# A change to a kernel

A Trainium2 kernel in raw Bass. Each change is traced through the code before it is run; then its result is given, and at the end why.

## The inputs

From the reference program:

~~~python
D_MODEL = 1024
BATCH = 1
SEQ = 1024
DEPTH = 1
DEC_BATCH = 8
DEC_SEQ = 8
PAST_LEN = 4096
PAGE_SIZE = 128
HEAD_DIM = 64
MIX_WIDTH = D_MODEL
RWKV_WIDTH = MIX_WIDTH // 2
ATTN_WIDTH = MIX_WIDTH - RWKV_WIDTH
RWKV_HEADS = RWKV_WIDTH // HEAD_DIM
ATTN_HEADS = ATTN_WIDTH // HEAD_DIM
DECAY_LORA = 32
AAA_LORA = 32
GATE_LORA = 96
RWKV_PROJ = 3 * RWKV_WIDTH + DECAY_LORA + AAA_LORA + GATE_LORA
IN_PROJ = RWKV_PROJ + 3 * ATTN_WIDTH
DILATED = ((128, 1), (512, 4), (2048, 16))
WIN_MAX = 2048
ROPE_THETA = 10000.0
N_GROUPS = 4
EXPERTS_PER_GROUP = 8
N_EXPERTS = N_GROUPS * EXPERTS_PER_GROUP
TOP_K_INNER = 2
EXPERT_FF = 256
PLE_DIM = 256
RMS_EPS = 1e-6
LNX_EPS = 1e-5 * HEAD_DIM
NEG_INF = -1e30
kernel_name = 'hymba_rwkv7_dilated_hmoe_step'
~~~

The reference program's inputs, by name, type and shape:

~~~text
x_prompt: float32 [1, 1024, 1024]
x_sample: float32 [8, 8, 1024]
cache_k_win: float32 [1, 8, 2048, 8, 64]
cache_v_win: float32 [1, 8, 2048, 8, 64]
state_wkv: float32 [1, 8, 8, 64, 64]
state_shift: float32 [1, 8, 1696]
p_prompt: float32 [1, 1, 1024, 256]
p_sample: float32 [1, 8, 8, 256]
norm_mix: float32 [1, 1024]
w_in: float32 [1, 1024, 3232]
mu_shift: float32 [1, 1696]
decay_w0: float32 [1, 512]
decay_w2: float32 [1, 32, 512]
iclr_a0: float32 [1, 512]
iclr_a2: float32 [1, 32, 512]
gate_g2: float32 [1, 96, 512]
k_k: float32 [1, 512]
k_a: float32 [1, 512]
r_k: float32 [1, 8, 64]
lnx_w: float32 [1, 512]
lnx_b: float32 [1, 512]
attn_out_norm: float32 [1, 512]
w_out: float32 [1, 1024, 1024]
norm_ffn: float32 [1, 1024]
router_group_w: float32 [1, 1024, 4]
router_group_b: float32 [1, 4]
router_expert_w: float32 [1, 1024, 32]
router_expert_b: float32 [1, 32]
expert_w_gate: float32 [1, 32, 1024, 256]
expert_w_up: float32 [1, 32, 1024, 256]
expert_w_down: float32 [1, 32, 256, 1024]
norm_ple: float32 [1, 1024]
ple_gate_w: float32 [1, 1024, 1024]
ple_proj: float32 [1, 256, 1024]
norm_final: float32 [1024]
~~~

## The kernel

This version passes the check below. Parts that the changes do not touch are left out, as marked.

~~~python
import numpy as np
import concourse.bass as bass
from concourse import mybir
from contextlib import ExitStack
D = 1024
KD = D // 128
S = 1024
NB, NT = 8, 8
TS = NB * NT
T = S + TS
CW = 64
NC = S // CW
NCH = NC + 1
H, E = 8, 64
RW = H * E
J = H // 2
LORA = 160
RP = 3 * RW + LORA
IP = RP + 3 * RW
TT = 9
CHUNKS = [(0, 352), (352, 352), (704, 384)]
# ... lines 22 to 52 left out
def raw_out(act, bank, n, raw, rows=128):
# ... lines 54 to 60 left out
def inputs(nc, g):
    with ExitStack() as ctx:
        sb = lambda n, s: ctx.enter_context(nc.sbuf_tensor(n, s, f32))
        sem = g.sems["inputs"].__getitem__
        bank = g.bank
# ... lines 66 to 70 left out
        edge, ends = g.edges[:, 3 * J:3 * J + 2, :], g.ends[:, 3 * J:3 * J + 2, :]
        rows = (128, 32)
        x_in = [sem(f"x{i}") for i in range(6)]
        squared, summed, meaned, rooted, normed, w_in, done, evac, tail, tail_evac, first, mixed, mixed_b, params = (
            sem(n) for n in NAMES["inputs"][6:])
        with nc.Block() as block:
# ... lines 77 to 100 left out
            def _(act):
                def squares(n, ks):
# ... lines 103 to 218 left out
def rwkv(nc, g):
    with ExitStack() as ctx:
        sb = lambda n, s: ctx.enter_context(nc.sbuf_tensor(n, s, f32))
# ... lines 222 to 238 left out
        st, w0t = sb("st", [128, 2, E]), sb("w0t", [128, E])
# ... lines 240 to 243 left out
        bank = g.bank
# ... lines 245 to 250 left out
        sn = flat(wt[:, :, :])[:, 0:NB * E].rearrange("p (b e) -> p b e", b=NB)
        yT, cen, squares = kk, flat(xb[:, :, :]), tmp
# ... lines 253 to 262 left out
        PER = {"z": 10, "x": 10, "t": 8}
# ... lines 264 to 266 left out
        turned_piece = lambda n: (SUBS[n][0], min(SUBS[n][1], NC - SUBS[n][0]))
# ... lines 268 to 275 left out
        at = {z: x for x, z in enumerate(SLOTS)}
        hs = lambda hh: slice(64 * hh, 64 * hh + 64)
        qs = lambda hh, c: hs(hh if c % 2 == 0 else 1 - hh)
# ... lines 279 to 284 stand in the diff
        def jobs(j):
# ... lines 286 to 304 left out
        s = g.sems["rwkv"] | g.sems["early"]
# ... lines 306 to 311 left out
        with nc.Block() as block:
            @block.sync
            def _(sp):
# ... lines 315 to 329 left out
                load_wg(0)
# ... lines 331 to 348 stand in the diff
                        next_w3("r", jn)
# ... lines 350 to 352 left out
                    if jn == J - 1:
                        for q in "rkv":
                            sp.wait_ge(s[q + "_mm"], 3 * J)
# ... lines 356 to 365 stand in the diff
            @block.tensor
            def _(pe):
# ... lines 368 to 372 left out
                def spread(of, out, part):
                    for tt in range(4 * part, min(4 * part + 4, TT)):
                        n = rows_of(tt)
                        for h in range(2):
                            mm = pe.matmul(out[E * h:E * h + E, 128 * (tt % 4):128 * (tt % 4) + n],
# ... lines 378 to 385 left out
                def job(j, q, n, rows=range(KD)):
# ... lines 387 to 391 left out
                    if rows[0] == 0 and i >= 3:
                        qb, nb, pb = todo[i - 3]
                        if pb is None:
                            pe.wait_ge(s["t_ev"], nb + 1)
                        else:
                            pe.wait_ge(s[qb + "_ev"], 3 * pb + nb + 1)
                    elif rows[0] == 0 and j == J:
                        pe.wait_ge(s["t_ev"], 6)
# ... lines 400 to 410 left out
                def attention_part(h):
# ... lines 412 to 416 left out
                    if h == 0:
                        pe.wait_ge(g.qkv_in, 16)
                        pe.wait_ge(s["b_xev"], PER["x"] * J)
                        pe.wait_ge(s["b_tev"], PER["t"] * J)
                    if kd == 0 and at_ >= 3:
                        qb, nb, pb = todo[at_ - 3]
                        if pb is None:
                            pe.wait_ge(s["t_ev"], 3 * (qb == "h") + nb + 1)
# ... lines 425 to 427 left out
                    if kd == KD - 1:
                        mm.then_inc(s["t_mm"], 1)
                def slot(j, x):
# ... lines 431 to 470 left out
                    elif z[0] == "bonus":
                        a, w = CHUNKS[z[1]]
                        pe.wait_ge(s["a_rkr"], j + 1)
                        mm = pe.matmul(out[:, 0:w], g.headones[:, :], tmp[:, a:a + w], start=True, stop=True)
                    elif z[0] == "gm":
                        pe.wait_ge(s["a_bk"], j + 1)
# ... lines 477 to 485 left out
                    elif z[0] == "v":
                        pe.wait_ge(s["a_v"], j + 1)
# ... lines 488 to 515 left out
                def between(j):
                    jn, jp = after(j), before(j)
                    ahead, behind = jn is not None, jp is not None
# ... lines 519 to 526 left out
                    if 0 <= j < J:
                        pe.wait_ge(s["b_xev"], PER["x"] * (j + 1))
                        pe.wait_ge(s["b_tev"], PER["t"] * (j + 1))
                        pe.wait_ge(s["v_ev"], 3 * j + 3)
                    if ahead and j <= 0:
# ... lines 532 to 534 left out
                    for n in range(3):
                        if ahead and n:
# ... lines 537 to 549 stand in the diff
                        group(3 + n)
                        if behind and n == 3:
                            pe.wait_ge(s["d_sq"], 3 * jp + 3)
                            head_sums(squares, bank[3]).then_inc(s["d_var"], 1)
                    if behind:
                        pe.wait_ge(s["d_rec"], jp + 1)
                        for part in range(3):
                            spread(stat, bank[NORM_SPREAD[part]], part).then_inc(s["d_bc"], 1)
                    for n in range(6):
                        if ahead:
                            job(j, "r", n // 2, halves[n % 2])
                        if behind and n == 1:
# ... lines 562 to 564 left out
                        if ahead and n == 1:
                            pe.wait_ge(s["a_sq"], jn + 1)
                            if behind:
                                pe.wait_ge(s["d_bcx"], 3 * jp + 1)
                            head_sums(tmp, bank[7]).then_inc(s["a_ss"], 1)
                        if ahead and n == 3:
                            pe.wait_ge(s["a_rec"], jn + 1)
                            if behind:
                                pe.wait_ge(s["d_bcx"], 3 * jp + 3)
                            for part in range(3):
                                spread(kstat, bank[KEY_SPREAD[part]], part).then_inc(s["a_nb"], 1)
# ... lines 576 to 580 left out
                def products_am(j):
                    pe.wait_ge(s["a_k"], j + 1)
# ... lines 583 to 595 left out
                def inverse_part(j, h):
# ... lines 597 to 600 left out
                    elif kind == "z":
                        pe.wait_ge(s["b_tev"], PER["t"] * j + 2 * (lv - 1) + sub + 1)
                    elif kind == "x":
                        if lv == 0:
                            pe.wait_ge(s["b_initx"], 2 * j + sub + 1)
                        pe.wait_ge(s["b_zev"], PER["z"] * j + 2 * lv + sub + 1)
                    else:
                        pe.wait_ge(s["b_xev"], PER["x"] * j + 2 * lv + sub + 1)
# ... lines 609 to 624 left out
                def step_u(j, c):
# ... lines 626 to 628 left out
                    if c < NC:
                        pe.wait_ge(s["c_sev"], (NC + 1) * j + c + 1)
# ... lines 631 to 635 left out
                    mm.then_inc(s["c_u"], 1)
# ... lines 637 to 639 left out
                    if c == 8:
                        pe.wait_ge(s["c_yev"], 2 * j + 1)
                    if c == NC:
                        pe.wait_ge(s["c_sev"], (NC + 1) * (j + 1))
                    for hh in range(2):
                        if c < NC:
                            pe.matmul(yout(c, hh), st[hs(hh), c % 2, :], query[hs(hh), c, :], start=True, stop=False)
                        else:
                            pe.matmul(yout(c, hh), g.ident[hs(hh), hs(hh)], w0s[hs(hh), 1, :, :], start=True, stop=False)
                def step_state(j, c):
                    pe.wait_ge(s["c_uev"], NCH * j + c + 1)
                    pe.wait_ge(s["c_uev1"], NCH * j + c + 1)
                    if c < NC:
                        for hh in range(2):
                            mm = pe.matmul(bank[2][hs(hh), SC], bkt[:, c, hh, :], uv[:, c, hh, :], start=False, stop=True)
                        mm.then_inc(s["c_s"], 1)
# ... lines 656 to 661 stand in the diff
                    def parts(n):
                        for h in todo[:n]:
# ... lines 664 to 675 left out
                    pe.wait_ge(s["a_query"], jp + 1)
# ... lines 677 to 679 left out
                    for c in range(NCH):
                        step_u(jp, c)
                        parts(1)
                        if j < J - 1 and c == 14:
                            pe.wait_ge(s["b_xev"], PER["x"] * (j + 1))
                            pe.wait_ge(s["b_tev"], PER["t"] * (j + 1))
# ... lines 686 to 698 left out
                        if j == J and c < 7:
                            attention_part(3 * KD + 2 * c + 1)
# ... lines 701 to 706 stand in the diff
                        mm = pe.matmul(bank[3][hs(hh), :], bkt[:, NC, hh, :], uvm[:, hh, :, :], start=True, stop=True)
                    mm.then_inc(s["c_s"], 1)
                pe.wait_ge(s["ready"], 1)
# ... lines 710 to 714 left out
            def _(act):
                def shift_out(j, q, n, b):
                    a, w = CHUNKS[n]
# ... lines 718 to 726 left out
                def attention_out(m):
                    i, n = m // 3, m % 3
                    a, w = CHUNKS[n]
                    act.wait_ge(s["t_mm"], m + 1)
                    act.activation((g.qr, g.kr)[i][:, a:a + w], bank[job_bank(J - 1, "qh"[i], n)][:, 0:w], ACT.Copy).then_inc(s["t_ev"], 1)
                def between(j):
                    jn, jp = after(j), before(j)
                    ahead, behind, own = jn is not None, jp is not None, 0 <= j < J
# ... lines 735 to 742 left out
                    def side(z):
# ... lines 744 to 746 left out
                        if z[0] == "start":
                            end = act.activation(w0s[:, :, :, :].rearrange("p a b t -> p b a t"),
                                                 b[:, 0:128].rearrange("p (b a t) -> p b a t", b=NB, a=2), ACT.Copy)
                        elif z[0] == "turn":
                            end = act.activation(w0t[:, :], b[:, 0:E], ACT.Copy)
                        elif z[0] in ("bk", "v"):
                            c0, c1 = 4 * z[1], min(4 * z[1] + 4, NCH)
                            if z[0] == "bk":
                                end = act.activation(bkt[:, c0:c1, :, :].rearrange("p c h e -> p (c h e)"), b[:, 0:128 * (c1 - c0)], ACT.Copy)
                            else:
                                for i in range(min(2, c1 - c0)):
                                    to = uv[64:128, c0 + i:c1:2, :, :].rearrange("p c h e -> p c (h e)")
                                    end = act.activation(to, b[64 * i:64 * i + 64, 0:128 * to.shape[1]].rearrange("p (c x) -> p c x", x=128), ACT.Copy)
# ... lines 760 to 766 stand in the diff
                        act.wait_ge(s["a_ar1"], j + 1)
                        act.activation(query[:, :, :], ar[:, :, 1, :], ACT.Copy).then_inc(s["a_query"], 1)
                    if ahead:
# ... lines 770 to 772 left out
                    if ahead and jn:
                        act.wait_ge(s["a_v"], jn)
                        act.wait_ge(s["a_rkr"], jn)
                        out("k", 0)
                    if ahead:
# ... lines 778 to 781 left out
                    if j == J - 1:
                        act.wait_ge(s["a_rkr"], J)
# ... lines 784 to 794 stand in the diff
                    if ahead and not jn:
# ... lines 796 to 798 left out
                    if ahead:
                        act.wait_ge(s["a_cum"], jn + 1)
                        act.activation(gain_before[:, :], cumb[:, :], ACT.Exp, scale=-LOGC)
                        out("k", 1)
                    if behind:
                        act.wait_ge(s["d_eps"], jp + 1)
                        act.activation(stat[:, :], stat[:, :], ACT.Sqrt).then_inc(s["d_root"], 1)
# ... lines 806 to 808 left out
                    if ahead:
# ... lines 810 to 812 left out
                        act.activation(gain[:, :], cum[:, :], ACT.Exp, scale=-LOGC).then_inc(s["a_exp"], 1)
                        act.wait_ge(s["a_kk"], jn + 1)
                        act.activation(tmp[:, :], kk[:, :], ACT.Square).then_inc(s["a_sq"], 1)
# ... lines 816 to 822 left out
                    if ahead:
                        act.wait_ge(s["a_max"], jn + 1)
                        act.activation(kstat[:, :], kstat[:, :], ACT.Sqrt).then_inc(s["a_root"], 1)
# ... lines 826 to 877 left out
            def _(dve):
# ... lines 879 to 890 left out
                        dve.tensor_copy(g.ends[:, J * KIND[q] + j, :], raw[:, S::NT + 1]).then_inc(s["ends"], 1)
# ... lines 892 to 902 left out
                    dve.tensor_tensor(cumb[:, :], cum[:, :], lw[:, :], ALU.subtract).then_inc(s["a_cum"], 1)
# ... lines 904 to 914 left out
                def between(j):
                    jn, jp = after(j), before(j)
                    ahead, behind, own = jn is not None, jp is not None, 0 <= j < J
# ... lines 918 to 960 left out
                        dve.tensor_scalar(stat[0:64, 16:18], bank[3][0:64, 16:18], 1.0 / E, LNX_EPS, ALU.mult, ALU.add).then_inc(s["d_eps"], 1)
# ... lines 962 to 971 left out
                    if behind:
                        for n, (a, w) in enumerate(SPANS):
                            dve.wait_ge(s["d_bc"], 3 * jp + n + 1)
                            dve.scalar_tensor_tensor(out=cen[:, a:a + w], in0=cen[:, a:a + w], scalar=param("lnx_w", jp),
                                                     in1=bank[NORM_SPREAD[n]][:, 0:w], op0=ALU.mult, op1=ALU.mult).then_inc(s["d_bcx"], 1)
# ... lines 977 to 980 left out
                    if behind:
                        dve.drain()
                        for n, (a, w) in enumerate(CHUNKS):
                            dve.wait_ge(s["g_mm"], 3 * jp + n + 1)
                            dve.tensor_tensor(cen[:, a:a + w], cen[:, a:a + w], bank[job_bank(j, "g", n)][:, 0:w], ALU.mult).then_inc(s["g_ev"], 1)
                    if ahead:
                        dve.wait_ge(s["a_ss"], jn + 1)
                        dve.tensor_scalar(kstat[:, 0:16], bank[7][:, 0:16], 1e-24, None, ALU.max)
                        dve.tensor_scalar(kstat[0:64, 16:18], bank[7][0:64, 16:18], 1e-24, None, ALU.max).then_inc(s["a_max"], 1)
# ... lines 990 to 992 left out
                    if ahead:
                        dve.wait_ge(s["a_root"], jn + 1)
                        dve.reciprocal(kstat[:, :], kstat[:, :]).then_inc(s["a_rec"], 1)
                    if own:
                        pairs(3)
                    if ahead:
                        for n, (a, w) in enumerate(SPANS):
                            dve.wait_ge(s["a_nb"], 3 * jn + n + 1)
                            dve.tensor_tensor(kk[:, a:a + w], kk[:, a:a + w], bank[KEY_SPREAD[n]][:, 0:w], ALU.mult).then_inc(s["a_nbx"], 1)
# ... lines 1002 to 1010 left out
                    if ahead:
                        if own:
                            wait_made(dve, j, at[("v", 4)])
                            dve.wait_ge(s["a_query"], j + 1)
                        dve.drain()
                        dve.wait_ge(s["a_exp"], jn + 1)
                        dve.scalar_tensor_tensor(out=ar[:, :, 0, :], in0=c3(kk[:, :]), scalar=-1.0, in1=c3(gain_before[:, :]), op0=ALU.mult, op1=ALU.mult)
                        dve.tensor_tensor(bk[:, :, 0, :], c3(tmp[:, :]), c3(gain_inv[:, :]), ALU.mult).then_inc(s["a_k"], 1)
                        dve.tensor_tensor(bk[:, :, 1, :], c3(k[:, :]), c3(gain_inv[:, :]), ALU.mult).then_inc(s["a_bk"], 1)
# ... lines 1020 to 1022 left out
                        dve.tensor_tensor(ar[:, :, 1, :], c3(r[:, :]), c3(gain[:, :]), ALU.mult).then_inc(s["a_ar1"], 1)
                        dve.scalar_tensor_tensor(out=tmp[:, :], in0=r[:, :], scalar=param("r_k", jn), in1=k[:, :], op0=ALU.mult, op1=ALU.mult).then_inc(s["a_rkr"], 1)
                        shift_in(jn, "v", 0)
                        shift_in(jn, "v", 1)
                def first_parts(j):
                    cs = lambda sub: slice(8 * sub, 8 * sub + 8)
                    x = xa[j % 2]
                    for sub in range(2):
# ... lines 1031 to 1033 left out
                        dve.tensor_tensor(x[:, cs(sub), :], b3(bank[MB[sub]], 8), br(g.m_level[:, 0, :], 8), ALU.mult)
                        dve.tensor_tensor(alow[:, cs(sub), :], b3(bank[EB[sub]], 8), br(g.m_low[:, 0, :], 8), ALU.mult)
# ... lines 1036 to 1042 stand in the diff
                    for sub in range(2):
                        dve.tensor_tensor(xb[:, cs(sub), :], xb[:, cs(sub), :], br(g.m_eye[:, :], 8), ALU.add).then_inc(s["b_initx"], 1)
                def inverse_out(j, h):
                    sub, lv, kind = h % 2, level(h), kind_of(h)
                    ev, od = b3(bank[EB[sub]], 4), b3(bank[OB[sub]], 4)
                    dve.wait_ge(s["b_" + kind], PER[kind] * j + 2 * lv + sub + 1)
# ... lines 1049 to 1060 left out
                def inverse_and_steps(j):
                    jp = before(j)
                    todo = list(range(PARTS)) if j < J else []
                    def parts(n):
                        for h in todo[:n]:
                            inverse_out(j, h)
# ... lines 1067 to 1073 stand in the diff
                        shift_in(j, "v", 2).then_inc(s["a_v"], 1)
                    if jp is None:
                        parts(PARTS)
                        return
                    for c in range(NCH):
                        dve.wait_ge(s["c_u"], NCH * jp + c + 1)
                        dve.tensor_copy(uv[0:64, c, 1, :], bank[1][0:64, 0:E]).then_inc(s["c_uev1"], 1)
                        parts(1)
                        if c < NC:
                            dve.wait_ge(s["c_s"], (NC + 1) * jp + c + 1)
                            dve.tensor_scalar(st[:, (c + 1) % 2, :], bank[2][:, SC], chunk_gain[:, jp % 2, c:c + 1], None, ALU.mult).then_inc(s["c_sev"], 1)
                        parts(1)
                    dve.drain()
                    dve.wait_ge(s["c_uev"], NCH * (jp + 1))
                    dve.wait_ge(s["c_y"], NCH * (jp + 1))
# ... lines 1089 to 1091 left out
                    last.then_inc(s["c_um"], 1)
                    dve.wait_ge(s["c_s"], (NC + 1) * (jp + 1))
                    dve.tensor_tensor(sn[:, :, :], bank[3][:, :].rearrange("p (b e) -> p b e", b=NB), s0[jp % 2][:, :, :], ALU.add)
                    dve.drain()
                    dve.tensor_tensor(sn[:, :, :], sn[:, :, :], seq_gain[:, jp % 2, :].unsqueeze(2).broadcast_to([128, NB, E]), ALU.mult).then_inc(s["d_in"], 1)
# ... lines 1097 to 1101 left out
                dve.memset(raw_r[:, 0:1], 0.0).then_inc(s["ready"], 1)
# ... lines 1103 to 1107 left out
SCALE = E ** -0.5
NSEL = 1280
KB = NSEL // 128
def attention(nc, g):
# ... lines 1112 to 1119 stand in the diff
        qr, kr = g.qr[:, 0:T], g.kr
        vt = sb("vt", [128, TT, 128])
# ... lines 1122 to 1133 left out
        s = g.sems["attention"]
# ... lines 1135 to 1137 left out
        TURNS = [(0, 4), (4, 4), (8, 3)]
# ... lines 1139 to 1152 left out
        for x, z in enumerate(slots):
# ... lines 1154 to 1158 left out
        def wait_slot_read(pe, j, x):
            pe.wait_ge(free[x % 2], uses(x % 2) * j + x // 2 + 1)
# ... lines 1161 to 1168 stand in the diff
                for j in range(J):
                    sp.wait_ge(s["q_done"], 2 * j + 2)
                    sp.dma_start(g.o_kT[128 * j:128 * j + 128, :], kr[:, :]).then_inc(s["q_outs"], 16)
                    sp.wait_ge(s["v_ev"], 3 * j + 3)
                    sp.dma_start(g.o_v[0:S, :].rearrange("(t p) c -> p t c", p=128)[:, :, 128 * j:128 * j + 128], vt[:, 0:8, :]).then_inc(s["q_outs"], 16)
                    sp.dma_start(g.o_v[S:T, 128 * j:128 * j + 128], vt[0:64, 8, :]).then_inc(s["q_outs"], 16)
                    sp.wait_ge(s["d_scored"], j + 1)
                    sp.dma_start(g.cache[:, :], g.d_vcj[j]).then_inc(s["vc_in"], 16)
                    if j + 1 < J:
                        sp.wait_ge(s["v_mm"], 3 * j + 3)
                        sp.dma_start(w3[:, :, :, :], g.d_wqkv[j + 1]).then_inc(s["q_w"], 16)
# ... lines 1180 to 1196 stand in the diff
                pool.drain()
                pool.memset(qd[:, :, :, :], 0.0).then_inc(s["zeroed"], 1)
                g.clear(pool, "feed_forward")
            @block.tensor
            def _(pe):
                def project(j):
                    if j:
                        pe.wait_ge(s["q_w"], 16 * j)
                    else:
                        pe.wait_ge(g.qkv_in, 16)
                    for i in range(2 if j else 0):
                        for n, (a, w) in enumerate(CHUNKS):
                            if i and n:
                                pe.wait_ge(free[n - 1], uses(n - 1) * j)
                            for k in range(KD):
# ... lines 1212 to 1218 stand in the diff
                                if j:
                                    pe.wait_ge(s["q_ev"], 6 * (j - 1) + 3 * n + c + 1)
                                pe.matmul(bank[QK[n][c]][:, 0:w], rot[:, :], (qr, kr)[n][:, a:a + w], start=True, stop=True).then_inc(s["q_rot"], 1)
# ... lines 1222 to 1401 left out
            def _(dve):
# ... lines 1403 to 1463 left out
                def decode_pick(j):
# ... lines 1465 to 1467 left out
                    dve.wait_ge(s["d_valued"], j + 1)
# ... lines 1469 to 1479 stand in the diff
                    for i in range(8):
# ... lines 1481 to 1500 left out
G, EPG, NE, FF = 4, 8, 32, 256
# ... lines 1502 to 1506 left out
NW, NX = 4, 3
# ... lines 1508 to 1510 left out
TURNS = [(e,) for e in range(SINGLES - 4 * len(PAIRED))]
# ... lines 1512 to 1514 left out
IN_TURN = [e for places in TURNS for e in places]
load_of = {e: n for n, e in enumerate(IN_TURN)}
turn_of = lambda e: next(u for u, places in enumerate(TURNS) if e in places)
# ... lines 1518 to 1520 left out
WSIZE = 2 * KD * FF + 2 * D
def rows_of(t):
    return min(128, T - 128 * t)
def split_weights(x):
    gate, up, down = x[:, 0:KD * FF], x[:, KD * FF:2 * KD * FF], x[:, 2 * KD * FF:WSIZE]
# ... lines 1526 to 1539 left out
def feed_forward(nc, g):
    with ExitStack() as ctx:
        sb = lambda n, s, d=f32: ctx.enter_context(nc.sbuf_tensor(n, s, d))
        bank = g.bank
# ... lines 1544 to 1584 left out
        s = g.sems["feed_forward"]
        kept, w_in, wd_in, xg_in = ([s[f"{n}{i}"] for i in range(m)] for n, m in (("kept", 3), ("w", NW), ("wd", NW), ("x", NX)))
        LOADS = ((gain, g.d_ffn_gain), (wr, g.d_wr), (br, g.d_br), (upper, g.d_upper), (iota, g.d_iota),
                 (w4, g.d_w4), (w32, g.d_w32), (fixed, g.d_fixed), (i32t, g.d_i32t), (valid, g.d_valid), (tokv, g.d_tokv), (pad_a, g.d_pad_a))
        with nc.Block() as block:
            @block.sync
            def _(sp):
                for dst, src in LOADS:
                    if dst is i32t:
                        sp.wait_ge(s["summed"], 1)
                    sp.dma_start(dst, src).then_inc(s["consts"], 16)
# ... lines 1596 to 1598 left out
                for t in range(TT):
                    sp.wait_ge(s["xnorm"], t + 1)
                    sp.dma_start(g.xn[128 * t:128 * t + 128, :], xn[:, t % 3, :]).then_inc(kept[t % 3], 16)
# ... lines 1602 to 1608 left out
                for u in range(turn_of(IN_TURN[NE - NW - 1]) + 2):
                    for m in (load_of[e] + NW for e in TURNS[u]):
                        if m < NE:
                            which = sp.value_load(order[0:1, IN_TURN[m]:IN_TURN[m] + 1], min_val=0, max_val=NE - 1)
                            sp.wait_ge(s["up"], u + 1)
                            load_chosen_up(sp, g, weights[m % NW], which, w_in[m % NW])
                    for m in (load_of[e] + NW for e in TURNS[u - 1] if u):
                        if m < NE:
# ... lines 1617 to 1624 stand in the diff
                pool.memset(g.h[64:128, TT - 1, :], 0.0).then_inc(s["zeroed"], 1)
                for i in range(3):
                    pool.wait_ge(kept[i], 16 * len(range(i, TT, 3)))
                pool.wait_ge(s["idx"], 1)
                for u, places in enumerate(TURNS):
                    if u == next(n for n, places in enumerate(TURNS) if max(places) >= NW):
# ... lines 1631 to 1633 left out
                    for i, e in enumerate(places):
# ... lines 1635 to 1638 left out
            def _(pe):
                def project(t):
                    r = rows_of(t)
                    for part, rows in ((0, g.rwT), (1, g.attT)):
# ... lines 1643 to 1651 left out
                        for i in range(2):
                            if t:
                                pe.wait_ge(s["evicted"], 4 * (t - 1) + 2 * part + i + 1)
                            for k in range(J):
                                if t == 0 and i == 0:
                                    if part == 0:
                                        if k == 0:
                                            pe.wait_ge(g.rw_in, 32)
                                        pe.wait_ge(g.wo_in[k], 16)
                                    else:
                                        pe.wait_ge(s["gained"], k + 1)
                                mm = pe.matmul(bank[2 * part + i][:, :], rows[:, k, 128 * t:128 * t + 128], wo[:, J * part + k, 512 * i:512 * i + 512],
                                               start=(k == 0), stop=(k == J - 1))
# ... lines 1665 to 1714 left out
                def up(u):
# ... lines 1716 to 1739 left out
                def down(u):
# ... lines 1741 to 2056 left out
def later_passes(nc, g):
    with ExitStack() as ctx:
        sb = lambda n, s, d=f32: ctx.enter_context(nc.sbuf_tensor(n, s, d))
        bank = g.bank
# ... lines 2061 to 2183 left out
def finish(nc, g):
    with ExitStack() as ctx:
        sb = lambda n, s: ctx.enter_context(nc.sbuf_tensor(n, s, f32))
        sem = g.sems["finish"].__getitem__
        bank = g.bank
# ... lines 2189 to 2318 left out
CACHE_POSITIONS = [x for x in range(1536) if x % 16 < 8] + list(range(1536, 2048))
def masks():
# ... lines 2321 to 2336 left out
    rot = np.zeros((128, 128))
# ... lines 2338 to 2342 left out
    count = log_count(np.arange(128)[:, None] + (S - 128) - np.arange(S)[None, :])
    r = np.arange(128)
    mcache = log_count(2048 + (r % NT)[:, None] - np.array(CACHE_POSITIONS)[None, :])
    token = NT * (r // 16) + r % NT
    own = np.arange(TS)[None, :]
    mnew = np.where(token[:, None] // NT == own // NT, log_count(token[:, None] % NT - own % NT), -8e30)
# ... lines 2349 to 2356 left out
    return dict(routing, mcache=f(mcache), mnew=f(mnew), own_tok=f(token[:, None] == own), own_half=f(own_half), cos=f(np.cos(ang)), sin=f(np.sin(ang)), rot=f(rot), count=f(count), m_low=f(low), m_level=f(level), m_pair=f(pair), m_seq=f(mseq), m_eye=f(two(s == t)),
                keep=f(np.broadcast_to(keep, (128, T))), ones=f(np.ones((128, 128))), headones=f(p // E == q // E), ident=f(p == q),
                center=f((p == q) - (p // E == q // E) / E), headsel=f(p // E == np.arange(2)[None, :]))
def lay_out(i):
# ... lines 2361 to 2383 left out
    return dict(masks(), kcj=kcj, wqkv=wqkv, wrkv=wrkv, x=x, wout=c(a["w_out"][0]), ffn_gain=over(a["norm_ffn"][0]), final_gain=over(a["norm_final"]),
# ... lines 2385 to 2388 left out
                edges=c(edges), stT=c(a["state_wkv"][0].transpose(1, 3, 0, 2).reshape(RW, NB * E)))
OUTS = dict(ends=(128, 3 * J + 2, 1 + NB), pwkv=(RW, E), swkv=(RW, NB * E), kT=(RW, T), v=(T, RW), y=(T, D))
NAMES = dict(
# ... lines 2392 to 2402 stand in the diff
    feed_forward="summed meaned rooted gained projected evicted added zeroed squared f_meaned f_rooted consts xnorm turned evac logits lev "
                 "p_in shifted exped counted ranked placed found idx ordered p_done p_out "
                 "x_turned xev up silu gated h_turned h down yev stored0 stored1 kept0 kept1 kept2 w0 w1 w2 w3 wd0 wd1 wd2 wd3 x0 x1 x2",
    later_passes="tok_in zero_in scat idx_in x_in turned xev up silu h down yev stored w0 w1 rows combined y0 y1",
    finish="gain_in combined squared meaned rooted normed turned evac gates sigd updated y_squared y_meaned y_rooted y_ready outs y0 y1 y2 y3")
NAMES = {stage: names.split() for stage, names in NAMES.items()}
class Parts:
    def __init__(self):
        self.sems, self.held = {}, {}
    def take(self, nc, stage):
        self.held[stage] = ExitStack()
        self.sems[stage] = {n: self.held[stage].enter_context(nc.semaphore(f"{stage}_{n}")) for n in NAMES[stage]}
# ... lines 2415 to 2417 left out
    def clear(self, pool, *stages):
        for stage in stages:
            for semaphore in self.sems[stage].values():
                pool.sem_clear(semaphore)
def build(nc, g):
    with ExitStack() as ctx:
        sb = lambda n, s, d=f32: ctx.enter_context(nc.sbuf_tensor(n, s, d))
        g.bank = [ctx.enter_context(nc.psum_tensor(f"bank{i}", [128, 512], f32)) for i in range(8)]
        for stage in ("early", "kept", "inputs", "rwkv"):
# ... lines 2427 to 2432 stand in the diff
            def _(pool):
# ... lines 2434 to 2437 left out
        g.xn = nc.dram_tensor("xn_rows", (TT * 128, D), f32, kind="Internal").ap()
        g.rw = nc.dram_tensor("rw_rows", (RW, T), f32, kind="Internal").ap()
        g.yb = nc.dram_tensor("y_rows", (sum(CAPS), D), f32, kind="Internal").ap()
        g.yb2 = nc.dram_tensor("y_rows_later", (NE * CAP, D), f32, kind="Internal").ap()
        g.h = sb("h", [128, TT, D])
        g.ss = sb("ss", [128, TT])
        with ExitStack() as mix:
            sm = lambda n, s, d=f32: mix.enter_context(nc.sbuf_tensor(n, s, d))
# ... lines 2446 to 2451 stand in the diff
                g.constants = [(g.ident[:, :], g.d_ident)]
                g.headones, g.center, g.headsel = se("headones", [128, 128]), se("center", [128, 128]), se("headsel", [128, 2])
                g.m_low, g.m_level, g.m_pair = se("m_low", [128, 2, CW]), se("m_level", [128, 7, CW]), se("m_pair", [128, 2, 128])
                g.m_seq, g.m_eye, g.keep = se("m_seq", [128, NB]), se("m_eye", [128, CW]), se("keep", [128, T])
                g.constants += [(g.headones[:, :], g.d_headones), (g.center[:, :], g.d_center), (g.headsel[:, :], g.d_headsel), (g.m_low[:, :, :], g.d_m_low), (g.m_level[:, :, :], g.d_m_level),
                                (g.m_pair[:, :, :], g.d_m_pair), (g.m_seq[:, :], g.d_m_seq), (g.m_eye[:, :], g.d_m_eye), (g.keep[:, :], g.d_keep)]
                g.ends, g.edges = se("ends", [128, 3 * J + 2, 1 + NB]), se("edges", [128, 3 * J + 2, NB])
# ... lines 2459 to 2487 left out
def kernel(**inputs):
# ... lines 2489 to 2499 left out
    ends = np.asarray(r["out_ends"]).transpose(1, 0, 2).reshape(-1, 1 + NB)[:RP]
# ... lines 2501 to 2508 left out
~~~

## The check

Each version is built for the chip and then run in the instruction-level simulator with its race detector on. The run must end, and the outputs must be finite and agree with the reference within bounds. A version can fail by a data race, a semaphore race, a deadlock, NaN or inf, wrong values, a read of memory that it has not written, or a refusal by the build. The simulator fills memory that was never written with NaN and refuses most reads of bytes that still belong to an earlier tile. The race detector takes semaphore waits and drains, with what follows from them, as order. Queue order serves between TensorE's matmuls and transposes, except in the row-tile case below; on another engine it does not order a compute instruction's write after an earlier compute instruction's read, whatever the distance. It also counts as data races, when nothing orders them, two engines on one PSUM bank and 32-partition quadrant, reads included; two matmuls from different row tiles of one tiling mode into one bank and quadrant; and two Pool instructions in which different Q7 cores both read or both write the same 16 partitions, the cores being counted from each operand's start partition. A wait on an engine's compute instruction covers its earlier compute instructions. Most reads of SBUF or PSUM bytes last written under another tensor's name are refused, padding included.

## Change 1, to the kernel above

~~~diff
--- before.py
+++ after.py
@@ -279,6 +279,7 @@
         both = lambda x: x.rearrange("p a t -> p (a t)")
         SC = slice(448, 512)
         CENTER, NORM_SPREAD, KEY_SPREAD = (7, 2, 3), (7, 2, 3), (2, 3, 7)
+        center_bank = lambda j, n: bank[0 if j == J - 1 and n == 2 else CENTER[n]]
         param = lambda name, j: g.prm[:, PC[name] + j:PC[name] + j + 1]
         before = lambda j: j - 1 if j >= 1 else None
         after = lambda j: j + 1 if j + 1 < J else None
@@ -331,18 +332,26 @@
                 load_wg(1)
                 for j in range(-1, J + 1):
                     jn, jp = after(j), before(j)
+                    if j == J:
+                        sp.wait_ge(s["a_rkr"], J)
+                        sp.wait_ge(s["b_xev"], PER["x"] * J)
+                        sp.wait_ge(s["b_tev"], PER["t"] * J)
+                        sp.dma_start(g.cos, g.d_cos).then_inc(g.turn_in, 16)
+                        sp.dma_start(g.sin, g.d_sin).then_inc(g.turn_in, 16)
+                        sp.wait_ge(s["c_sev"], (NC + 1) * (J - 1) + NB + 4)
+                        sp.dma_start(g.rot, g.d_rot).then_inc(g.turn_in, 16)
                     if jp is not None:
                         sp.wait_ge(s["c_sev"], (NC + 1) * (jp + 1))
-                        sp.dma_start(g.o_pwkv[128 * jp:128 * jp + 128, :], st[:, NC % 2, :]).then_inc(s["c_outs"], 16)
+                        sp.dma_start(g.o_pwkv[128 * jp:128 * jp + 128, :], st[:, NC % 2, :]).then_inc(g.c_outs, 16)
                         sp.wait_ge(s["d_in"], jp + 1)
-                        sp.dma_start(g.o_swkv[128 * jp:128 * jp + 128, :], sn[:, :, :].rearrange("p b v -> p (b v)")).then_inc(s["c_outs"], 16)
+                        sp.dma_start(g.o_swkv[128 * jp:128 * jp + 128, :], sn[:, :, :].rearrange("p b v -> p (b v)")).then_inc(g.c_outs, 16)
                         if jp + 2 < J:
                             load_s0(jp + 2)
                     if jn is not None:
                         next_w3("k", jn)
                     if jp is not None:
                         sp.wait_ge(s["g_ev"], 3 * jp + 3)
-                        sp.dma_start(g.rw[128 * jp:128 * jp + 128, :], cen).then_inc(s["rw_out"], 16)
+                        sp.dma_start(g.rw[128 * jp:128 * jp + 128, :], cen).then_inc(g.rw_out, 16)
                         if jp + 2 < J:
                             load_wg(jp + 2)
                     if jn is not None:
@@ -356,10 +365,7 @@
                         sp.dma_start(g.w3[:, :], g.d_wqkv[0].rearrange("p k i c -> p (k i c)")).then_inc(g.qkv_in, 16)
                     if jn == J - 1:
                         sp.wait_ge(s["ends"], 3 * J)
-                        sp.dma_start(g.o_ends, g.ends[:, :, :]).then_inc(s["out_ends"], 16)
-                sp.wait_ge(s["out_ends"], 16)
-                sp.wait_ge(s["c_outs"], 32 * J)
-                sp.wait_ge(s["rw_out"], 16 * J)
+                        sp.dma_start(g.o_ends, g.ends[:, :, :]).then_inc(g.out_ends, 16)
             @block.gpsimd
             def _(pool):
                 g.clear(pool, "attention")
@@ -537,13 +543,8 @@
                             job(j, "w", n)
                             job(j, "a", n)
                         group(n)
-                    if behind:
-                        pe.wait_ge(s["c_yev"], 2 * (jp + 1))
-                        pe.wait_ge(s["c_last"], jp + 1)
-                        for n, (a, w) in enumerate(CHUNKS):
-                            if n == 2:
-                                pe.wait_ge(s["d_in"], jp + 1)
-                            pe.matmul(bank[CENTER[n]][:, 0:w], g.center[:, :], yT[:, a:a + w], start=True, stop=True).then_inc(s["d_mean"], 1)
+                    if behind and ahead or j == J - 1:
+                        centers(jp)
                     for n in range(6):
                         if ahead and j >= 0 and n >= 2:
                             job(j, "k", n // 2, halves[n % 2])
@@ -656,6 +657,14 @@
                     for hh in range(2):
                         mm = pe.matmul(yout(c, hh), uv[:, c, hh, :], gm[:, c, hh, CW:128], start=False, stop=True)
                     mm.then_inc(s["c_y"], 1)
+                def centers(jp):
+                    for n, (a, w) in enumerate(CHUNKS):
+                        pe.wait_ge(s["c_yev"], 2 * jp + min(n + 1, 2))
+                        if n == 2:
+                            pe.wait_ge(s["c_last"], jp + 1)
+                            if jp < J - 1:
+                                pe.wait_ge(s["d_in"], jp + 1)
+                        pe.matmul(center_bank(jp, n)[:, 0:w], g.center[:, :], yT[:, a:a + w], start=True, stop=True).then_inc(s["d_mean"], 1)
                 def inverse_and_steps(j):
                     jp = before(j)
                     todo = list(range(PARTS)) if j < J else []
@@ -701,6 +710,8 @@
                     if j == J - 1:
                         attention_part(6)
                         attention_part(7)
+                    if j == J:
+                        centers(jp)
                     pe.wait_ge(s["c_um"], jp + 1)
                     pe.wait_ge(s["c_yev"], 2 * (jp + 1))
                     for hh in range(2):
@@ -760,7 +771,7 @@
                         else:
                             c0, m = SUBS[z[1]] if z[0] == "bv" else turned_piece(z[1])
                             if z == ("turned", 0) and behind:
-                                act.wait_ge(s["c_outs"], 32 * (jp + 1))
+                                act.wait_ge(g.c_outs, 32 * (jp + 1))
                             end = act.activation((bv if z[0] == "bv" else wt)[:, c0:c0 + m, :], b[:, 0:m * CW].rearrange("p (c x) -> p c x", c=m), ACT.Copy)
                         end.then_inc(free[x % 2], 1)
                     if own:
@@ -784,11 +795,11 @@
                         attention_out(0)
                     if behind:
                         if jp:
-                            act.wait_ge(s["rw_out"], 16 * jp)
+                            act.wait_ge(g.rw_out, 16 * jp)
                         for n, (a, w) in enumerate(CHUNKS):
                             act.wait_ge(s["d_mean"], 3 * jp + n + 1)
-                            act.activation(squares[:, a:a + w], bank[CENTER[n]][:, 0:w], ACT.Square)
-                            act.activation(cen[:, a:a + w], bank[CENTER[n]][:, 0:w], ACT.Copy).then_inc(s["d_sq"], 1)
+                            act.activation(squares[:, a:a + w], center_bank(jp, n)[:, 0:w], ACT.Square)
+                            act.activation(cen[:, a:a + w], center_bank(jp, n)[:, 0:w], ACT.Copy).then_inc(s["d_sq"], 1)
                     if own:
                         side(("bk", 0))
                         side(("v", 0))
@@ -1036,7 +1047,7 @@
                         dve.drain()
                         dve.tensor_tensor(x[:, cs(sub), :], x[:, cs(sub), :], br(g.m_eye[:, :], 8), ALU.add)
                         if sub == 0 and j >= 2:
-                            dve.wait_ge(s["rw_out"], 16 * (j - 1))
+                            dve.wait_ge(g.rw_out, 16 * (j - 1))
                         dve.tensor_tensor(xb[:, evens(sub), :], b3(bank[EB[sub]], 8)[:, 0:8:2, :], br(g.m_level[:, 5, :], 4), ALU.mult)
                         dve.tensor_tensor(xb[:, odds(sub), :], b3(bank[OB[sub]], 4), br(g.m_level[:, 5, :], 4), ALU.mult).then_inc(s["b_init"], 1)
                     dve.drain()
@@ -1067,7 +1078,7 @@
                         del todo[:n]
                     if jp is not None:
                         if jp:
-                            dve.wait_ge(s["c_outs"], 32 * jp)
+                            dve.wait_ge(g.c_outs, 32 * jp)
                         dve.memset(st[:, 0, :], 0.0).then_inc(s["c_sev"], 1)
                     if j < J:
                         first_parts(j)
@@ -1112,8 +1123,8 @@
     with ExitStack() as ctx:
         sb = lambda n, s: ctx.enter_context(nc.sbuf_tensor(n, s, f32))
         bank = g.bank
-        cos, sin = sb("cos", [128, T]), sb("sin", [128, T])
-        rot, count = sb("rot", [128, 128]), sb("count", [128, S])
+        cos, sin, rot = g.cos, g.sin, g.rot
+        count = sb("count", [128, S])
         mcache, mnew = sb("mcache", [128, NSEL]), sb("mnew", [128, TS])
         own_tok, own_half = sb("own_tok", [128, TS]), sb("own_half", [128, 2, 128])
         w3 = g.w3[:, :].rearrange("p (k i c) -> p k i c", i=3, k=KD)
@@ -1161,8 +1172,7 @@
         with nc.Block() as block:
             @block.sync
             def _(sp):
-                for dst, src in ((cos, g.d_cos), (sin, g.d_sin), (rot, g.d_rot), (count, g.d_count), (mcache, g.d_mcache),
-                                 (mnew, g.d_mnew), (own_tok, g.d_own_tok)):
+                for dst, src in ((count, g.d_count), (mcache, g.d_mcache), (mnew, g.d_mnew), (own_tok, g.d_own_tok)):
                     sp.dma_start(dst[:, :], src).then_inc(s["tables"], 16)
                 sp.dma_start(own_half[:, :, :], g.d_own_half).then_inc(s["tables"], 16)
                 sp.dma_start(g.cache[:, :], g.d_kcj[0]).then_inc(s["k_in"], 16)
@@ -1180,17 +1190,18 @@
                         sp.wait_ge(s["d_valued"], j + 1)
                         sp.dma_start(g.cache[:, :], g.d_kcj[j + 1]).then_inc(s["k_in"], 16)
                 sp.wait_ge(s["v_mm"], 3 * J)
-                sp.dma_start(g.rwT[:, 3:J, :], g.rw.rearrange("(j p) t -> p j t", p=128)[:, 3:J, :]).then_inc(g.rw_in, 16)
                 sp.dma_start(g.h[:, 0:8, :], g.d_x[0:S, :].rearrange("(t p) d -> p t d", p=128)).then_inc(g.x_in, 16)
                 sp.dma_start(g.h[0:TS, 8, :], g.d_x[S:T, :]).then_inc(g.x_in, 16)
                 sp.wait_ge(s["s_qk"], 8 * J)
                 sp.wait_ge(s["d_scored"], J)
                 sp.wait_ge(s["q_outs"], 48 * J)
-                sp.dma_start(g.rwT[:, 0:3, :], g.rw.rearrange("(j p) t -> p j t", p=128)[:, 0:3, :]).then_inc(g.rw_in, 16)
+                sp.wait_ge(g.rw_out, 16 * J)
+                sp.dma_start(g.rwT[:, :, :], g.rw.rearrange("(j p) t -> p j t", p=128)).then_inc(g.rw_in, 16)
                 sp.wait_ge(s["d_valued"], J)
                 for k in range(KD):
                     sp.dma_start(g.wo[:, k, :], g.d_wout[128 * k:128 * k + 128, :]).then_inc(g.wo_in[k], 16)
-                sp.wait_ge(s["q_outs"], 48 * J)
+                sp.wait_ge(g.c_outs, 32 * J)
+                sp.wait_ge(g.out_ends, 16)
             @block.gpsimd
             def _(pool):
                 pool.memset(vt[64:128, TT - 1, :], 0.0)
@@ -1212,7 +1223,7 @@
                                 mm = pe.matmul(bank[QK[i][n]][:, 0:w], w3[:, k, i, :], g.uT[:, k, a:a + w], start=(k == 0), stop=(k == KD - 1))
                             mm.then_inc(s["q_mm"], 1)
                     if j == 0:
-                        pe.wait_ge(s["tables"], 128)
+                        pe.wait_ge(g.turn_in, 48)
                     for n, (t0, m) in enumerate(VJ):
                         if n < 2:
                             for c, (a, w) in enumerate(CHUNKS):
@@ -1469,11 +1480,13 @@
                     dve.scalar_tensor_tensor(out=picked[:, :, :], in0=bank[2][:, 0:256].rearrange("p (a c) -> p a c", a=2), scalar=drtotal[:, 0:1],
                                              in1=own_half[:, :, :], op0=ALU.mult, op1=ALU.mult).then_inc(s["d_pick"], 1)
                 dve.wait_ge(s["zeroed"], 1)
-                dve.wait_ge(s["tables"], 128)
+                dve.wait_ge(g.turn_in, 48)
                 for j in range(J):
                     if j >= 2:
                         add_squares(j - 1)
                     rotate(j)
+                    if j == 0:
+                        dve.wait_ge(s["tables"], 80)
                     soften(j, 0)
                     soften(j, 1)
                     decode_soften(j)
@@ -1617,8 +1630,10 @@
                             which = sp.value_load(order[0:1, IN_TURN[m]:IN_TURN[m] + 1], min_val=0, max_val=NE - 1)
                             sp.wait_ge(s["down"], u)
                             load_chosen_down(sp, g, weights[m % NW], which, wd_in[m % NW])
-                sp.wait_ge(s["down"], turn_of(IN_TURN[NE - 3]) + 1)
+                sp.wait_ge(s["down"], turn_of(IN_TURN[NE - 4]) + 1)
                 for k in range(KD):
+                    if k == WSIZE // D:
+                        sp.wait_ge(s["up"], turn_of(IN_TURN[NE - 3]) + 1)
                     sp.dma_start(g.wp[:, k, :], g.d_pgate[128 * k:128 * k + 128, :]).then_inc(g.wp_in[k], 16)
             @block.gpsimd
             def _(pool):
@@ -2392,11 +2407,11 @@
     early="s_const k_mm w3_r w3_k w3_v wwa_in0 edges",
     inputs="x0 x1 x2 x3 x4 x5 squared summed meaned rooted normed w_in done evac tail tail_evac first mixed mixed_b params",
     rwkv="wwa_in1 wg_in0 wg_in1 s0_in0 s0_in1 v_mm r_mm w_mm a_mm g_mm k_ev v_ev r_ev w_ev a_ev g_ev "
-                 "ends out_ends a_cum a_kk a_sq a_ss a_max a_root a_rec a_nb a_nbx a_exp a_k a_bk a_v a_rkr a_ar1 a_query "
+                 "ends a_cum a_kk a_sq a_ss a_max a_root a_rec a_nb a_nbx a_exp a_k a_bk a_v a_rkr a_ar1 a_query "
                  "b_am b_init b_initx b_slot b_free0 b_free1 b_z b_zev b_x b_xev b_t b_tev "
-                 "c_u c_uev c_uev1 c_s c_sev c_y c_yev c_last c_um c_outs "
-                 "d_in d_mean d_sq d_var d_eps d_root d_rec d_bc d_bcx rw_out ready t_mm t_ev",
-    kept="qkv_in mixed_in rw_in wo0 wo1 wo2 wo3 wo4 wo5 wo6 wo7 wp0 wp1 wp2 wp3 wp4 wp5 wp6 wp7",
+                 "c_u c_uev c_uev1 c_s c_sev c_y c_yev c_last c_um "
+                 "d_in d_mean d_sq d_var d_eps d_root d_rec d_bc d_bcx ready t_mm t_ev",
+    kept="qkv_in mixed_in rw_in turn_in c_outs rw_out out_ends wo0 wo1 wo2 wo3 wo4 wo5 wo6 wo7 wp0 wp1 wp2 wp3 wp4 wp5 wp6 wp7",
     attention="tables q_w q_mm q_ev q_rot q_done qd_done v_mm v_ev q_outs k_in vc_in zeroed "
                  "s_qk s_neg s_exp s_rt s_slot s_free0 s_free1 s_pv s_oev sq_done "
                  "d_scored d_read d_raised d_exped d_valued d_pick",
@@ -2427,6 +2442,7 @@
             g.take(nc, stage)
         g.s_const = g.sems["early"]["s_const"]
         g.qkv_in, g.x_in, g.rw_in = (g.sems["kept"][n] for n in ("qkv_in", "mixed_in", "rw_in"))
+        g.turn_in, g.c_outs, g.rw_out, g.out_ends = (g.sems["kept"][n] for n in ("turn_in", "c_outs", "rw_out", "out_ends"))
         g.wo_in, g.wp_in = ([g.sems["kept"][f"{n}{k}"] for k in range(KD)] for n in ("wo", "wp"))
         with nc.Block() as block:
             @block.gpsimd
@@ -2446,6 +2462,8 @@
             g.w3 = sm("w3", [128, 3 * KD * 128])
             g.mixed = sm("mixed", [128, (2 * J + 1) * T])
             g.qr, g.kr = g.mixed[:, 0:T + 1 + NB], g.mixed[:, T + 1 + NB:2 * T + 1 + NB]
+            g.cos, g.sin = g.mixed[:, 3 * T:4 * T], g.mixed[:, 7 * T:8 * T]
+            g.rot = g.mixed[:, 2 * T + 1 + NB + NB * E:2 * T + 1 + NB + NB * E + 128]
             with ExitStack() as early:
                 se = lambda n, s, d=f32: early.enter_context(nc.sbuf_tensor(n, s, d))
                 g.uT = g.h[:, :, :].rearrange("p t d -> p (t d)")[:, 0:KD * T].rearrange("p (k t) -> p k t", k=KD)
~~~

### Trace

1. Inventory.
- `center_bank(j, n)` picks bank 0 for j = 3, n = 2, else 7, 2, 3.
- The rwkv sync queue at j = 4 gains three loads into `g.cos`, `g.sin` and `g.rot`, each adding 16 to `g.turn_in`. `c_outs`, `rw_out` and `out_ends` move to the kept set, and three end waits go.
- PE: `centers(jp)` is called in `between` or, for jp = 3, in `inverse_and_steps(J)`.
- ACT: the `c_outs` and `rw_out` waits are renamed, and Square/Copy read `center_bank`.
- DVE: the `rw_out` and `c_outs` waits are renamed.
- Attention: the tables become views of `g.mixed`; `tables` takes five loads instead of eight; the two `rwT` loads become one; the end waits change; PE and DVE wait on `turn_in`, and DVE later on `tables` at 80.
- Feed-forward: the `wp` load waits are reshaped.
- `NAMES`, `build` and the `g.cos`, `g.sin`, `g.rot` views follow.

2. Which calls does `centers` get? In `between`, the condition `behind and ahead or j == J - 1` holds at j = 1 and 2 (jp = 0, 1) and at j = 3 (jp = 2). At j = 4, `ahead` is false and j is not 3, so `between` skips it, while `inverse_and_steps(4)` calls `centers(3)`. That gives four calls and 12 increments of `d_mean`. ACT waits for `3 * jp + n + 1`, at most 12. The counts agree.

3. Does `centers(3)` wait in a circle? It waits on `c_yev` 7, then 8, then `c_last` 4, and skips `d_in` because jp = 3. `d_in` comes after `c_s` from the bank 3 matmuls, which PE issues afterwards, so skipping it is needed. `c_yev` 8 was already required before those bank 3 matmuls. The producer of `c_last` is in left-out lines; it must depend only on the y products, all issued by then, for this to clear. No cycle appears in the printed code.

4. Banks at that point. Bank 3 takes the last state product, so n = 2 goes to bank 0, which no printed line shows busy there. `job_bank` and the slot banks are left out. For n = 1, bank 2 is written at columns 0 to 351. DVE read `bank[2][:, SC]` for `c_sev`, and PE waited `c_sev` at `(NC + 1) * (j + 1)` at c = NC, so those reads are done. Could the c = NC y product itself lie in bank 2? That `c_sev` wait hints at it, and n = 1 no longer waits on `c_last`, which now comes only at n = 2. PSUM conflicts count by bank and quadrant, as the Trainium skill's page "PSUM — Partial Sum Buffer" states. `yout` and the increment of `c_last` are left out, so this stays a possible race rather than a shown one.

5. The ACT reads follow the same function: `center_bank(3, 2)` is bank 0, with width 384 under 512. The operands are legal for ACT. The moved squares and cen evacuation matches the producer.

6. Table loads. `g.cos` is `mixed[:, 3264:4352]` and `g.sin` is `mixed[:, 7616:8704]`, each T = 1088 wide; `mixed` has 9 * 1088 = 9792 columns. `g.rot` starts at 2176 + 9 + 512 = 2697 and ends at 2825, below 3264. `g.qr` and `g.kr` end at 1097 and 2185. The three regions are disjoint and in bounds. The cos and sin loads wait on `a_rkr` 4, `b_xev` 40 and `b_tev` 32; the rot load also waits on `c_sev` 17 * 3 = 51... NC is 16, so 51 + 12 = 63, within the total 68. Which rwkv tensors share those columns is left out, so a hazard there can be neither shown nor excluded.

7. `turn_in`: three loads give 48. PE waits 48 before `rot` and DVE waits 48 before `rotate(0)`. `tables` has four loads in the loop plus `own_half`, giving 80; DVE waits 80 before `soften(0, 0)`. These sums are exact.

8. Kept semaphores. `c_outs` reaches 32 * 4 = 128, and attention waits `32 * J`. `rw_out` reaches 64, and the `rwT` load waits `16 * J`. `out_ends` reaches 16 and is awaited. The removed final `q_outs` wait duplicated the one above on the same queue. The reload of `g.rw` from DRAM is therefore ordered after its stores.

9. `rw_in`. Before, the load of `rwT[:, 3:J, :]` added 16 and the load of `rwT[:, 0:3, :]` added 16, giving 32. Both hunk lines are replaced by one:
`sp.dma_start(g.rwT[:, :, :], ...).then_inc(g.rw_in, 16)`.
It runs once, outside the j loop. A DMA contributes only its stated increment; "DMA: Bandwidth & Descriptors" describes up to 16 engine completions adding up to that total. The new total is 16.

10. Who consumes it? In feed-forward, `project(0)` with part 0, i 0, k 0 executes `pe.wait_ge(g.rw_in, 32)`. No hunk touches that line. Could another increment make up the 16? `g.rw_in` is its own kept semaphore; `mixed_in` is bound to `g.x_in`, and no hunk adds a second increment. The old pair exactly filled 32. The semaphore stays at 16.

11. Consequence. PE stops before its first output-projection matmul, `projected` never rises, `h` is never completed, and the routing, `xnorm` and `up` waits downstream never clear. The sync queue then stops at `sp.wait_ge(s["xnorm"], t + 1)`. Nothing in that stage can raise `rw_in`.

12. The `wp` hunk. WSIZE = 2 * 8 * 256 + 2048 = 6144, and divided by 1024 this gives 6, so k = 6 and 7 wait on `up`. These waits come after the stall and cannot undo it.

13. Weighing. The possible bank 2 conflict of step 4 and the aliasing of step 6 come earlier in time but rest on unseen lines. The count of 16 against a wait for 32 is certain on every schedule. The forecast is a hang in the feed-forward stage, with PE waiting forever on `rw_in`.

Verdict before the run: it deadlocks (chance of passing: 3 in 100).

### Result

The version failed with a data race.

~~~text
PsumBankConflict: PSUM bank conflict (core 0): Activation READ(bank2) and the earlier PE WRITE(bank2) both use PSUM bank 2, partitions 0-31, and nothing orders them: the earlier instruction is PE instruction #4331 and engine Activation is only synchronized with PE instructions through #4329.
Prior Instruction I-5616 :  PE Matmult wait:S[rwkv_c_yev]>=8 out=[dt.float32@bank2_set:[[512, 128], [1, 352]]] in=[dt.float32@mixed_set+4704:[[9792, 128], [1, 352]], dt.float32@center_set:[[128, 128], [1, 128]]] start_tensor_calc=True stop_tensor_calc=True tile_size=(128, 128) tile_position=(0, 0)  update:S[rwkv_d_mean]++1
Current Instruction I-6279 : ACT Activation wait:S[rwkv_c_y]>=68 out=[dt.float32@mixed_set+5376:[[9792, 128], [1, 64]]] in=[dt.float32@bank2_set:[[512, 128], [1, 64]], 0, 1, 0] func=ActivationFunctionType.Copy  update:S[rwkv_c_last]++1
~~~

## Trying a fix

Step 4 found it: PE #4331 is `centers(3)` at n = 1, writing bank 2 while ACT's `c_last` copy, behind `c_y` 68, reads it. `c_last` must be awaited from n = 1. Steps 9 and 10 hold too: `rw_in` reaches 16, so its wait for 32 needs 16.

~~~diff
--- before.py
+++ after.py
@@ -661,8 +661,8 @@
                     for n, (a, w) in enumerate(CHUNKS):
                         pe.wait_ge(s["c_yev"], 2 * jp + min(n + 1, 2))
-                        if n == 2:
+                        if n == 1:
                             pe.wait_ge(s["c_last"], jp + 1)
-                            if jp < J - 1:
-                                pe.wait_ge(s["d_in"], jp + 1)
+                        if n == 2 and jp < J - 1:
+                            pe.wait_ge(s["d_in"], jp + 1)
                         pe.matmul(center_bank(jp, n)[:, 0:w], g.center[:, :], yT[:, a:a + w], start=True, stop=True).then_inc(s["d_mean"], 1)
                 def inverse_and_steps(j):
@@ -1672,5 +1672,5 @@
                                     if part == 0:
                                         if k == 0:
-                                            pe.wait_ge(g.rw_in, 32)
+                                            pe.wait_ge(g.rw_in, 16)
                                         pe.wait_ge(g.wo_in[k], 16)
                                     else:
~~~

The wait at n = 1 puts the bank 2 write after the ACT copy that raises `c_last`, and PE queue order keeps n = 2 behind it. That copy needs only `c_y` 68, issued earlier, so no circle appears. The single `rwT` load now satisfies the wait for 16. Remaining risks are bank 0 at n = 2, the table loads into `g.mixed`, and output DMAs that outlive the removed end waits, all resting partly on left-out lines. Chance of passing: 62 in 100.

The patched version failed with a data race.

~~~text
PsumBankConflict: PSUM bank conflict (core 0): PE WRITE(bank3) and the earlier DVE READ(bank3) both use PSUM bank 3, partitions 0-31, and nothing orders them: the earlier instruction is DVE instruction #738 and engine PE is only synchronized with DVE instructions through #737. Two engines may not access one 2048-byte PSUM bank within the same 32-partition quadrant at the same time, reads included and whether or not their bytes overlap (here partitions 0-127 on DVE and 0-127 on PE): the bank is one single-ported RAM per partition and the hardware does not arbitrate. On trn2 the NEFF runs to completion and NRT reports TRAINIUM_NC_ERROR_TYPE_PSUM_COLLISION (NRT_EXEC_COMPLETED_WITH_ERR, code 1004), a colliding read can return corrupted data and a colliding Activation or DVE write is mostly dropped; measured for every pairing of a PE write, an Activation read or write and a DVE read or write in one block, clean across quadrants and across banks. Order the two with a semaphore wait, or put them on different banks. (neuron-cc's scheduler fences such pairs, in a pass concourse does not run; 
~~~

### A second try, on top of the first

The first fault is gone and another one that it hid now shows. DVE #738 reads bank 3, and PE is ordered only through #737. This likely is the `sn` addition right after the instruction that raises `c_um`, which PE awaits before the last bank 3 state product. The PE write is not named in the cut message. The printed candidate is `head_sums(squares, bank[3])` in `between(J)`: it waits for `d_sq` 12, which the new `centers(3)` lets ACT reach without `d_in`. Before the change, `d_in` at n = 2 preceded it. `centers(3)` cannot wait there, since `d_in` needs the later `c_s` 68. The repair waits for `d_in` right after that product at j = J, where every later bank 3 write is covered.

~~~diff
--- before.py
+++ after.py
@@ -718,4 +718,6 @@
                         mm = pe.matmul(bank[3][hs(hh), :], bkt[:, NC, hh, :], uvm[:, hh, :, :], start=True, stop=True)
                     mm.then_inc(s["c_s"], 1)
+                    if j == J:
+                        pe.wait_ge(s["d_in"], jp + 1)
                 pe.wait_ge(s["ready"], 1)
                 between(-1)
~~~

`d_in` 4 follows the DVE read of bank 3, so all PE writes in `between(4)` are ordered behind it. DVE reaches `d_in` with `c_s` 68, `c_y` 68 and `c_uev` 68, all fed by work already issued, so no circle appears. The output loads of `st`, `sn` and `cen` whose end waits went, and the unseen owners of the table columns, remain the main risk. The wait on `rw_in` has not been reached by a run yet. Chance of passing: 66 in 100.

The patched version passed the check.

The run confirms the three waits together under the check; no run tested the `rw_in` hunk alone, and the patched version was not run on a chip. The faults are cured. The cut message does not name the PE write of the second race, so that it is `head_sums` is inferred. A wait just before `head_sums` is enough only if no left-out matmul of `between(J)` writes bank 3 earlier. "The output loads of `st`, `sn` and `cen`" are stores, as in `sp.dma_start(g.o_pwkv[`.

## Why change 1 failed

The rule comes from the check's text and the message: two engines on one bank and quadrant need an order. Before the change, the removed block waited for `c_last` before every chunk, so the last y evacuation was complete before any of these matmuls.

A chip could be harmed: the PSUM page says overlapping accesses raise `PSUM_COLLISION` and can return wrong data, and a matmul that runs first overwrites the y values not yet copied.

The second race falls under the same rule: a wait also orders everything later in its queue, so when one is skipped for its own chunk, the later writes to that bank need another wait, unless one already covers them.

The trace in hindsight. Step 4 went wrong. It asked whether the c = NC product lies in bank 2 and noted that "n = 1 no longer waits on `c_last`", then left it as only possible, and step 13 ranked it below the later hang. The printed `if c == NC: pe.wait_ge(s["c_sev"], (NC + 1) * (j + 1))` stands before the c = NC product and matches DVE's read of `bank[2][:, SC]`. Together with the removed `c_last` wait, it pointed strongly at a shared bank.

Step 3 called skipping `d_in` needed, which holds inside `centers(3)`, but never asked what else that wait protected. DVE's read of `bank[3]` and the later `head_sums` write are both printed, so a likely second data race was in view before feed-forward.

Steps 9 and 10 counted `rw_in` correctly, and the patched version waits for 16, but the race is met first.

To carry over. When a PE block moves earlier and its waits are split or skipped per chunk, list for each chunk's PSUM bank the last reader on another engine and the wait that covers it. Do the same for later PE writes to that bank that relied on the skipped wait.
